# A change to a kernel

A Trainium2 kernel in raw Bass. Each change is traced through the code before it is run; then its result is given, and at the end why.

## The inputs

From the reference program:

~~~python
D_MODEL = 1024
BATCH = 1
SEQ = 256
DEPTH = 2
D_CONV_A = 512
CONV_A_WIDTH = 3
D_CONV_B = 512
CONV_B_WIDTH = 31
N_HEADS = 16
HEAD_DIM = 64
D_ATTN = N_HEADS * HEAD_DIM
BLOCK_Q = 128
N_GROUPS = 4
EXPERTS_PER_GROUP = 8
N_EXPERTS = N_GROUPS * EXPERTS_PER_GROUP
TOP_K = 2
D_EXPERT = 512
ROW_CHUNK = 256
LN_EPS = 1e-5
DEEPNORM_ALPHA = (2 * DEPTH) ** 0.25
DEEPNORM_BETA = (8 * DEPTH) ** -0.25
N_EVEN = (DEPTH + 1) // 2
N_ODD = DEPTH // 2
D_IN_EVEN = 3 * D_CONV_A + 2 * D_CONV_B
D_MIX_EVEN = D_CONV_A + D_CONV_B
N_HEADS_2 = D_MODEL // HEAD_DIM
MOBA_HEADS = N_HEADS_2 // 2
DIL_HEADS = N_HEADS_2 - MOBA_HEADS
MOBA_BLOCK = 256
MOBA_TOPK = 3
MOBA_QCHUNK = 16
DIL_PAIRS = ((128, 1), (512, 4), (2048, 16))
DIL_BLOCK = 128
NSA_HEADS = N_HEADS_2
NSA_GROUPS = 4
NSA_HPG = NSA_HEADS // NSA_GROUPS
NSA_CMP_LEN = 32
NSA_CMP_STRIDE = 16
NSA_CMP_HIDDEN = 2 * HEAD_DIM
NSA_SEL_BLOCK = 64
NSA_SEL_TOPN = 16
NSA_WINDOW = 512
NSA_WIN_BLOCK = 128
NSA_QCHUNK = 32
def setup_inputs(seed=0):
    out = dict(first_inputs(seed))
    for name, value in second_inputs(seed + 1).items():
        if name != "x":
            out[name + "_2"] = value
    return out
def setup_inputs(seed=0):
    import zlib
    import numpy as np
    out = dict(_drawn_inputs(seed))
    spreads = {}
    factors = {'even_conv_b_bias': 4.733,
     'even_norm_b_b': 8.0,
     'router_group_b': 8.0,
     'router_expert_b': 7.54,
     'norm_mix_2': 8.0,
     'norm_ffn_2': 5.122,
     'norm_ple_2': 200.0,
     'qn_moba_2': 8.0,
     'kn_moba_2': 8.0,
     'qn_dil_2': 8.0,
     'kn_dil_2': 8.0,
     'qn_nsa_2': 8.0,
     'kn_cmp_2': 88.179,
     'kn_slc_2': 8.0,
     'kn_win_2': 8.0,
     'cmp_k_pos_2': 8.0,
     'cmp_k_b1_2': 64.0,
     'cmp_k_b2_2': 170.788,
     'cmp_v_pos_2': 23.47,
     'cmp_v_b1_2': 200.0,
     'cmp_v_b2_2': 64.0}
    for name, (base, spread) in spreads.items():
        noise = np.random.default_rng([zlib.crc32(name.encode()), seed]).standard_normal(out[name].shape)
        drawn = base * np.exp(spread * noise) if base else spread * noise
        out[name] = jnp.asarray(drawn.astype(out[name].dtype))
    for name, factor in factors.items():
        out[name] = (out[name] * factor).astype(out[name].dtype)
    return out
~~~

## The kernel

This version passes the check below. Parts that the changes do not touch are left out, as marked.

~~~python
from contextlib import ExitStack
import numpy as np
import concourse.bass as bass
from concourse import mybir
F32 = mybir.dt.float32
I32 = mybir.dt.int32
U32 = mybir.dt.uint32
F32R = mybir.dt.float32r
ALU = mybir.AluOpType
ACT = mybir.ActivationFunctionType
AX = mybir.AxisListType
P = 128
S = 256
D = 1024
DC = D // P
NT = S // P
DEPTH = 2
NE = 32
NG = 4
F_E = 512
NH = 16
HD = 64
FFN = 2816
FC = FFN // P
NCMP = 15
ALPHA = (2 * DEPTH) ** 0.25
LN_EPS = 1e-5
RMS_EPS = 1e-6
NEG = -1e30
BIG = 3e38
WIN = 32
W2 = 2 * WIN
NOV = S * 2 // WIN - 1
SLOTS = 2 * S
YR = NE * WIN
# ... lines 36 to 91 left out
class Queue:
    def __init__(self, sem):
        self.sem, self.n, self.items, self.seen = sem, 0, [], {}
    def wait(self, *toks):
        for t in toks:
# ... lines 97 to 102 left out
            if self.seen.get(sem.name, 0) < v:
                self.seen[sem.name] = v
                self.items.append(("wait", sem, v))
    def op(self, fn, *toks):
        self.wait(*toks)
        self.n += 1
        self.items.append(("inc", fn, self.sem, 1))
        return self.sem, self.n
# ... lines 111 to 117 left out
    def last(self):
        return (self.sem, self.n) if self.n else None
# ... lines 120 to 145 left out
def kernel_body(nc, I, out):
    ctx = ExitStack()
    with ctx:
# ... lines 149 to 154 left out
        X = sb("X", [P, NT, D])
        XHL = sb("XHL", [P, 2, DC, S], F32R)
        XH, XL = XHL[:, 0, :, :], XHL[:, 1, :, :]
        R = sb("R", [P, NT, D])
# ... lines 159 to 168 left out
        yi = sb("yi", [P, 2 * NT], U32)
        ps = [ctx.enter_context(nc.psum_tensor(f"ps{i}", [P, 512], F32)) for i in range(8)]
        ys = nc.dram_tensor("ys", [YR + SLOTS + WIN, D], F32, kind="Internal").ap()
        tv = nc.dram_tensor("tv", [2, NH, 384], F32, kind="Internal").ap()
        PE, DV, AC, PL = (Queue(sem(n)) for n in ("s_pe", "s_dve", "s_act", "s_pool"))
# ... lines 174 to 179 left out
        c_yg = [Counter(sem(f"s_yg{i}")) for i in range(NT)]
# ... lines 181 to 185 left out
        def C(name, rows=P):
            a, b = CONST_COLS[name]
            return cst[0:rows, a:b]
        ident, ones = C("ident"), C("ones")
# ... lines 190 to 195 left out
        class Area:
            def __init__(self):
                self.at = self.at_r = 0
            def take(self, *shape):
                v = arena[:, self.at:self.at + int(np.prod(shape))]
                self.at += int(np.prod(shape))
                assert self.at <= AW, self.at
                return shaped(v, shape)
# ... lines 204 to 215 left out
        def stage():
            toks = [q.last() for q in (PE, DV, AC, PL)]
# ... lines 218 to 223 left out
        free = [None] * 8
        loads = []
        pieces = []
        def load(*parts, split=True):
            n = len(loads)
            loads.append({"parts": parts, "released": None, "arrived": [c_ring[n % NRING].next(16) for _ in parts][-1]})
# ... lines 230 to 237 left out
        def prepare(k):
# ... lines 239 to 241 left out
            t = AC.op(lambda e: e.activation(hi, src, ACT.Copy), arrived(n), piece_free.get(k - NB))
# ... lines 243 to 262 left out
        def cols(w, c0):
            for r in (0, 512):
                load((lambda s: s.rearrange("p (c n) -> p c n", c=4), w[r:r + 512, c0:c0 + 512].rearrange("(c p) n -> p c n", p=P)))
        def cols256(w, c0):
            load((lambda s: s.rearrange("p (c n) -> p c n", c=8), w[:, c0:c0 + 256].rearrange("(c p) n -> p c n", p=P)))
        def plan_loads():
# ... lines 269 to 272 left out
            for c0 in (512, 1024, 0):
                for i in range(2):
                    cols256(w, c0 + 256 * i)
# ... lines 276 to 278 left out
            for c0 in range(0, 2048, 256):
                cols256(w, c0)
            rows(w[:, 2048:3072], 0, 1024)
            rows(I["odd_w_o"][0], 0, 1024)
            moe_loads(1)
            for i in range(DEPTH):
                if i == 0:
                    for c0 in range(0, 3072, 512):
                        cols(I["w_in_ab_2"][0], c0)
# ... lines 288 to 303 stand in the diff
                    if j < FC // 2:
                        cols256(I["w_ffn_gate_2"][i], 256 * j)
                        cols256(I["w_ffn_up_2"][i], 256 * j)
                    if j:
                        rows(I["w_ffn_down_2"][i], 256 * (j - 1), 256)
# ... lines 309 to 322 left out
        def transposed(src, toks):
            done = []
            for tt in range(NT):
                for h in range(2):
                    b = 2 * tt + h
                    bank = ps[b]
                    for q in range(4):
                        o, i = bank[:, q * P:q * P + P], src[:, tt, (4 * h + q) * P:(4 * h + q) * P + P]
                        fn = lambda e, o=o, i=i: e.transpose(o, i, ident)
# ... lines 332 to 337 left out
                    k = AC.op(lambda e, oh=oh, i=i: e.activation(oh, i, ACT.Copy), t)
# ... lines 339 to 342 left out
        def part(src, hi, lo, toks):
            t = AC.op(lambda e: e.activation(hi, src, ACT.Copy), toks)
            return DV.op(lambda e: e.tensor_tensor(lo, src, hi.bitcast(F32), ALU.subtract), t)
        def by_tokens(lhs, n_chunks, banks, toks, chunks, c0=0):
            for c in range(c0, c0 + n_chunks):
# ... lines 348 to 350 left out
                for tt in range(NT):
                    for l, w, first, last in ((lh, wl, True, False), (lh, wh, False, False), (ll, wh, False, True)):
                        for h in range(2):
                            b = banks[2 * tt + h]
                            if c == 0:
                                PE.wait(free[b])
                            fn = lambda e, b=b, l=l[:, tt * P:tt * P + P], w=w[:, h * 512:h * 512 + 512], a=c == 0 and first, z=c == chunks - 1 and last: e.matmul(
                                ps[b][:, :], l, w, start=a, stop=z)
                            if last and ((tt == 1 and h == 1) or c == chunks - 1):
# ... lines 360 to 363 left out
            return [done[b] for b in banks]
        def small_product(w, n, bank, out, toks, dst):
            PE.wait(toks, free[bank])
            for c in range(DC):
                fn = lambda e, c=c: e.matmul(ps[bank][0:2 * n, :], w[:, c, :], XHL[:, :, c, :], start=(c == 0), stop=(c == DC - 1))
                if c < DC - 1:
                    PE.quiet(fn)
                else:
                    t = PE.op(fn)
            t = AC.op(lambda e: e.activation(dst[0:2 * n, :], ps[bank][0:2 * n, :], ACT.Copy), t)
            free[bank] = [t]
            for tt in range(NT):
                for h in (1, 0):
                    at = h * S + tt * P
                    fn = lambda e, tt=tt, h=h, at=at: e.matmul(out[:, tt, :], dst[0:2 * n, at:at + P], C(f"fold{n}", 2 * n), start=(h == 1), stop=(h == 0))
                    if tt and not h:
                        return PE.op(fn)
                    PE.quiet(fn, t)
        def by_channels(n_out, banks, toks, first=()):
            for hf in range(2):
# ... lines 384 to 386 left out
                for i in range(n_out):
                    PE.wait(free[banks[i]])
# ... lines 389 to 402 left out
        def by_token_cols(groups, toks):
            for q in range(4):
                wh, wl, tok, k = next_piece()
                PE.wait(tok, toks)
                wh, wl = (v.rearrange("p (c n) -> p c n", c=2) for v in (wh, wl))
                for tt in range(NT):
                    for c0, n, banks in groups:
                        PE.wait(free[banks[tt]] if q == 0 else None)
                    for c in range(2):
                        x, rows_ = 2 * q + c, slice(tt * P, tt * P + P)
                        for l, w, first, last in ((XH, wl, True, False), (XH, wh, False, False), (XL, wh, False, True)):
                            for c0, n, banks in groups:
                                b = banks[tt]
                                fn = lambda e, b=b, l=l[:, x, rows_], w=w[:, c, c0:c0 + n], n=n, a=x == 0 and first, z=x == 7 and last: e.matmul(
                                    ps[b][:, 0:n], l, w, start=a, stop=z)
                                if last and (c == 1):
                                    t = done[b] = PE.op(fn)
                                else:
                                    PE.quiet(fn)
                piece_free[k] = t
            return [[done[b] for b in banks] for _, _, banks in groups]
# ... lines 424 to 441 left out
        def layer_norm(toks, gb):
            ks, res = {}, []
# ... lines 444 to 459 left out
        def rms_to(toks, g, after=None):
            gb = load_rows(g)
            res = []
            ss = nst[:, 0, 0:NT]
            ks = [AC.op(lambda e, tt=tt: e.activation(R[:, tt, :], X[:, tt, :], ACT.Square, accum_out=ss[:, tt:tt + 1]), of_tile(toks, tt), after)
# ... lines 465 to 477 left out
        hg = sb("hg", [P, 8])
# ... lines 479 to 494 left out
        def table_of(func):
            AC.op(lambda e: e.activation(dummy[:, 1:2], dummy[:, 0:1], func), k_dummy, AC.last())
# ... lines 497 to 518 left out
        def conv_mixer():
            kx = transposed(X, k_x * 2)
            A = stage()
# ... lines 522 to 528 left out
            kg = []
            for j in range(2):
                tv_ = by_channels(2, (4, 5), kx)
# ... lines 532 to 596 left out
            for tap in range(3):
                t2 = []
# ... lines 599 to 625 left out
            ks = [AC.op(lambda e, i=i: e.activation(yb[:, i, :], gc[:, i, :], ACT.Silu, scale=cw[:, i, 35:36], bias=cw[:, i, 36:37]), t)
                  for i in range(4)]
            free[4], free[5] = [kd], [t]
            ks = part(yb, yh[:, 4:8, :], yl[:, 4:8, :], ks)
# ... lines 630 to 632 left out
        def moe(layer, toks):
            kx = transposed(X, toks)
            A = stage()
            rb = rbt[:, layer, :]
            XsT = A.take(DC, SLOTS + WIN)
            Yg = XsT.rearrange("p c s -> p (c s)")[:, 0:2 * NT * D].rearrange("p (a b) -> p a b", b=D)
# ... lines 639 to 660 left out
            goh, gt, gi = S_(NT, NG), S_(NT, NG), S_(NT)
# ... lines 662 to 693 left out
            for tt in range(NT):
                fn = lambda e, tt=tt: e.matmul(szT, M[:, tt, :], ones, start=(tt == 0), stop=(tt == 1))
                if tt:
                    ksT = PE.op(fn)
# ... lines 698 to 710 left out
            t0 = V(lambda e: e.tensor_copy(size, sz), kr)
# ... lines 712 to 740 left out
            w2, wt = S_(NT), S_(2, NT)
            def rest_of_routing():
# ... lines 743 to 745 left out
                t2 = V(lambda e: e.tensor_scalar(wt[:, 0, :], w2, 1.0, None, ALU.add), ka2)
# ... lines 747 to 749 left out
                k_wt = V(lambda e: e.tensor_tensor(wt[:, 1, :], wt[:, 0, :], w2, ALU.mult), t)
# ... lines 751 to 771 left out
                c_ = V(lambda e: e.tensor_tensor(pk, pk, er, ALU.subtract), a, k_pm)
                c_ = V(lambda e: e.tensor_scalar(pk, pk, float(YR), None, ALU.add), c_)
                c_ = V(lambda e: e.tensor_tensor(pk, pk, far, ALU.mult), c_, b)
                yield
                c_ = V(lambda e: e.tensor_tensor(er, er, pk, ALU.add), c_)
                k_yi = V(lambda e: e.tensor_copy(yi[:, :].rearrange("p (a b) -> p a b", b=NT), er), c_)
# ... lines 778 to 803 left out
            y_done = [None, None]
            xe_done = {}
            def gather(e_):
                ap = oi[0:1, e_:e_ + 1]
                PL.wait(k_oi, k_xs, kz, up_done.get(e_ - 2))
# ... lines 809 to 838 left out
            usb_done, turned, split_done, sil_done, down_done = {}, {}, {}, {}, {}
            def turn(e_):
                i = e_ % 2
                tb = ps[TB][:, 0:8 * WIN].rearrange("p (m c n) -> p m c n", m=2, c=4)
                PE.wait(usb_done[e_], free[TB])
                for m in range(2):
                    for f in range(4):
                        at = m * F_E + f * P
                        fn = lambda e, m=m, f=f, at=at: e.matmul(tb[:, m, f, :], usb[i][0:W2, at:at + P], C("fold", W2), start=True, stop=True)
                        if m and f == 3:
                            turned[e_] = PE.op(fn)
                        else:
                            PE.quiet(fn)
                t = AC.op(lambda e: e.activation(sil[i], tb[:, 0, :, :], ACT.Silu), turned[e_], sil_done.get(e_ - 2))
                t = sil_done[e_] = DV.op(lambda e: e.tensor_tensor(hh[i], sil[i], tb[:, 1, :, :], ALU.mult), t, split_done.get(e_ - 2))
                free[TB] = [t]
                split_done[e_] = part(hh[i], hT[i][:, :, 0:WIN], hT[i][:, :, WIN:W2], [t, down_done.get(e_ - 2)])
            def down(e_):
                i = e_ % 2
                PE.wait(split_done[e_])
                for f in range(4):
# ... lines 860 to 863 left out
                    for w, last in ((wl, False), (wh, True)):
                        for h in range(2):
                            fn = lambda e, f=f, h=h, w=w, last=last: e.matmul(ps[YB[h]][0:W2, :], hT[i][:, f, :], w[:, h * 512:h * 512 + 512],
                                                                              start=(f == 0 and not last), stop=(f == 3 and last))
                            if last and h:
# ... lines 869 to 872 left out
                ks = []
                for h in range(2):
                    k = AC.op(lambda e, h=h: e.activation(low[h][0:WIN, :], ps[YB[h]][WIN:W2, :], ACT.Copy), t, low_free[h])
                    k = low_free[h] = DV.op(lambda e, h=h: e.tensor_tensor(ysb[i][0:WIN, h * 512:h * 512 + 512], low[h][0:WIN, :], ps[YB[h]][0:WIN, :], ALU.add), k, y_done[i])
                    free[YB[h]] = [k]
                    ks.append(k)
                y_done[i] = PL.dma(lambda e: e.dma_start(ys[e_ * WIN:e_ * WIN + WIN, :], ysb[i][0:WIN, :]), c_y[i], ks)
            low_free = [None, None]
            free[TB] = [k_lg]
            free[5] = free[6] = [k_st, t0, tp]
            slices, late = rest_of_routing(), None
            gather(0)
            for e_ in range(NE + 1):
# ... lines 886 to 891 left out
                if e_ >= 1:
                    turn(e_ - 1)
# ... lines 894 to 899 left out
            k_wt, k_yi, k_ofl, k_al = late
# ... lines 901 to 909 left out
            first = [q.last() for q in (PE, AC, DV, PL)] + [t for t in y_done]
# ... lines 911 to 914 left out
            for k in range(NOV):
                sap, eap = oi[0:1, NE + k:NE + k + 1], oi[0:1, NE + NOV + k:NE + NOV + k + 1]
                def pick(e, sap=sap):
                    r = e.value_load(sap, min_val=0, max_val=SLOTS)
                    return e.tensor_copy(xo, XsT[:, :, bass.ds(r, WIN)])
                tx = bg.bump(pick, ov["pool"], t_pe)
                def piece(c, t_free):
                    def fn(e, c=c, eap=eap):
# ... lines 923 to 925 left out
                        src = w[bass.ds(r, 1), r0:r0 + P, :].rearrange("o p n -> p (o n)")
# ... lines 927 to 936 left out
                for f in range(4):
                    tt_ = bp.bump(lambda e, f=f: e.transpose(tb[:, f, :], ho[0:WIN, f * P:f * P + P], ident[0:WIN, 0:WIN]), ov["pe"], tm)
# ... lines 939 to 944 left out
                for h in range(2):
                    te = ba.bump(lambda e, h=h: e.activation(yo[0:WIN, h * 512:h * 512 + 512], ps[YB[h]][0:WIN, :], ACT.Copy), ov["act"], t_pe, t_y)
                def put(e, sap=sap):
                    r = e.value_load(sap, min_val=0, max_val=SLOTS)
                    return e.dma_start(ys[bass.ds(r + YR, WIN), :], yo[0:WIN, :])
                t_y = ba.dma(put, ov["y"], te)
                bp.wait(te)
# ... lines 952 to 964 stand in the diff
                                                                       ALU.mult, ALU.add), t))
            return r
        sp_branch = {}
        def stick(toks):
            kx = transposed(X, toks)
            A = stage()
            qT, kT, oh, ol = A.take(8, S), A.take(8, S), A.take_r(8, S), A.take_r(8, S)
            zb = [A.take(2, 384) for _ in range(5)]
            tb = [A.take(2, 384) for _ in range(5)]
            V = R
            k_q = {}
            for j in range(8):
                b = (4 + 2 * (j % 2), 5 + 2 * (j % 2))
                ts = by_channels(2, b, kx)
                for h in range(2):
                    i = 2 * (j % 4) + h
                    o = ps[b[h]][:, 0:S]
                    if j < 4:
                        k = AC.op(lambda e, i=i, o=o: e.activation(qT[:, i, :], o, ACT.Copy, scale=float(HD ** -0.5)), ts[h])
                    else:
                        k = DV.op(lambda e, i=i, o=o: e.tensor_copy(kT[:, i, :], o), ts[h])
# ... lines 986 to 990 left out
            for tt in range(NT):
                for h in range(2):
                    b = 2 * tt + h
                    o = V[:, tt, h * 512:h * 512 + 512]
                    if h:
                        t = AC.op(lambda e, b=b, o=o: e.activation(o, ps[b][:, :], ACT.Copy), k[b])
# ... lines 997 to 1000 left out
            strict, suffix = C("strict"), C("suffix")
            zk, done_a, sp, ta, ko = {}, {}, {}, {}, []
            def score(p):
                u, k = p % 5, []
                for h in range(2):
                    b, r = 2 * (p % 2) + h, slice(HD * h, HD * h + HD)
                    PE.wait(free[b], k_q[0, p], k_q[1, p])
                    PE.quiet(lambda e, b=b, r=r: e.matmul(ps[b][:, 0:S], kT[r, p, 0:P], qT[r, p, :], start=True, stop=True))
                    t = PE.op(lambda e, b=b, r=r: e.matmul(ps[b][:, S:384], kT[r, p, P:S], qT[r, p, P:S], start=True, stop=True))
                    k.append(DV.op(lambda e, b=b, u=u, h=h: e.tensor_tensor(zb[u][:, h, :], ps[b][:, 0:384], strict, ALU.add), t, done_a.get(p - 5)))
                    free[b] = k[-1:]
                t = AC.op(lambda e: e.activation(tb[u], zb[u], ACT.Abs), k)
                t = AC.op(lambda e: e.activation(tb[u], tb[u], ACT.Exp, scale=-1.0), t)
                zk[p] = AC.op(lambda e: e.activation(tb[u], tb[u], ACT.Ln, bias=1.0), t)
# ... lines 1015 to 1017 left out
            def attend(p):
# ... lines 1019 to 1026 left out
                ta[p] = AC.op(lambda e: e.activation(zb[u], zb[u], ACT.Exp), k)
            def weigh(p):
                u, b = p % 5, 6 + p % 2
                PE.wait(ta[p], kv, free[b])
                for h in range(2):
                    hh = 2 * p + h
                    r = slice(HD * h, HD * h + HD)
                    PE.quiet(lambda e, h=h, r=r, hh=hh, b=b: e.matmul(ps[b][r, 0:S], V[:, 0, hh * HD:hh * HD + HD], zb[u][:, h, 0:S], start=True, stop=False))
                    t = PE.op(lambda e, h=h, r=r, hh=hh, b=b: e.matmul(ps[b][r, P:S], V[:, 1, hh * HD:hh * HD + HD], zb[u][:, h, S:384], start=False, stop=True))
                done_a[p] = t
                k = part(ps[b][:, 0:S], oh[:, p, :], ol[:, p, :], t)
# ... lines 1038 to 1050 left out
            return residual([0, 1, 2, 3], k, ALPHA, R)
        def head_norm(width, gain, scale, dst, banks, tbanks, work, toks):
            nh = width // HD
            ss, res = S_(NT, nh), []
            if scale != 1.0:
                g2 = S_(1)
# ... lines 1057 to 1087 stand in the diff
            for tt in range(NT):
                b, o = banks[tt], dst(tt)
                k = DV.op(lambda e, b=b, o=o: e.tensor_copy(o, ps[b][:, 0:width]), toks[tt])
                free[b] = [k]
                res.append(k)
            return res
        def bias_loader(bias, db, heads, which):
            used = {}
            tok = {}
            def fetch(p):
                a, kind = heads(p), which(p)
                b = bias[p % 3]
                base = (kind * NH + a) * 384
                PL.wait(used.get(p - 3))
                for lo, n in ((0, P), (P, S)):
                    src = bass.AP(tv.tensor, base, [[1, P], [db * 384, 2], [1, n]])
                    tok[p] = PL.dma(lambda e, b=b, lo=lo, n=n, src=src: e.dma_start(b[:, :, lo:lo + n], src), c_bias[p % 3])
            return fetch, tok, used
        def softmaxes(n_jobs, job, turned_to, scr, pT, stats):
            work, scr_free, pT_free = {}, {}, {}
            def scores(n):
# ... lines 1109 to 1112 left out
                k = DV.op(lambda e: e.tensor_tensor(s_, ps[b][:, 0:384], j["bias"][:, ::-1], ALU.add), t, j["biased"], scr_free.get(n - 4))
                free[b] = [k]
                j["done"](k)
                w = work[n] = {"sum": sm}
                if n >= 1:
                    inverse(n - 1)
                k1 = DV.op(lambda e: e.tensor_reduce(mx[:, 1:2], s_[:, 0:S], AX.X, ALU.max, negate=True), k)
                if n >= 1:
                    scale(n - 1, 0)
                k0 = DV.op(lambda e: e.tensor_reduce(mx[:, 0:1], s_[:, S:384], AX.X, ALU.max, negate=True), k)
                if n >= 1:
                    scale(n - 1, 1)
                w["exp"] = [AC.op(lambda e: e.activation(s_[:, 0:S], s_[:, 0:S], ACT.Exp, bias=mx[:, 1:2], accum_out=sm[:, 1:2]), k1),
                            AC.op(lambda e: e.activation(s_[:, S:384], s_[:, S:384], ACT.Exp, bias=mx[:, 0:1], accum_out=sm[:, 0:1]), k0)]
                w["gate"], w["scr"] = j["gate"], s_
            def inverse(n):
                w = work[n]
                sm = w["sum"]
                k = DV.op(lambda e: e.reciprocal(sm, sm), w["exp"])
# ... lines 1132 to 1134 left out
            def scale(n, tile):
                w = work[n]
# ... lines 1137 to 1139 left out
            def turn(n):
                w, b = work[n], 4 + n % 2
                s_ = w["scr"]
                PE.wait(w["scaled"], free[b])
                PE.quiet(lambda e: e.transpose(ps[b][:, 0:P], s_[:, S:384], ident))
                PE.quiet(lambda e: e.transpose(ps[b][:, P:S], s_[:, 0:P], ident))
# ... lines 1146 to 1154 stand in the diff
                    scores(n)
                elif n == n_jobs:
                    inverse(n - 1)
                    scale(n - 1, 0)
                    scale(n - 1, 1)
        def out_and_residual(oh, ol, toks):
            k = by_tokens(lambda c: (oh[:, c, :], ol[:, c, :]), 8, [0, 1, 2, 3], toks, 8)
            return residual([0, 1, 2, 3], k, 1.0, X)
        def mixer_ab(toks):
            kr = rms_to(toks, I["norm_mix_2"][0])
            kx = transposed(R, kr)
# ... lines 1166 to 1172 stand in the diff
            stats = [(S_(2), S_(2)) for _ in range(4)]
            fetch, k_bias, b_used = bias_loader(bias, 1, lambda p: 2 * p, lambda p: 0 if p < 4 else 1)
# ... lines 1175 to 1187 stand in the diff
                r = slice(HD * h, HD * h + HD)
                def done_(k):
                    if h:
                        b_used[p] = k
                        if p + 3 < 8:
                            fetch(p + 3)
                return {"q": qT[r, p, :], "k": kT[r, p, :], "ready": kq[p // 4] + kk[p // 4], "bias": bias[p % 3][:, h, :],
                        "biased": k_bias[p], "done": done_, "gate": None}
            def weigh(n, pT_, k):
                p, h = n // 2, n % 2
                b = 6 + p % 2
                r = slice(HD * h, HD * h + HD)
                PE.wait(k, kv[p // 4], free[b] if h == 0 else None)
                PE.quiet(lambda e: e.matmul(ps[b][r, 0:S], V[:, 0, n * HD:n * HD + HD], pT_[:, 0:S], start=True, stop=False))
                t = PE.op(lambda e: e.matmul(ps[b][r, P:S], V[:, 1, n * HD:n * HD + HD], pT_[:, S:384], start=False, stop=True))
                if h:
                    k = part(ps[b][:, 0:S], oh[:, p, :], ol[:, p, :], t)
# ... lines 1205 to 1207 left out
            softmaxes(NH, job, weigh, scr, pT, stats)
            return out_and_residual(oh, ol, ko)
        def mixer_nsa(toks):
            kr = rms_to(toks, I["norm_mix_2"][1])
            kx = transposed(R, kr)
            A = stage()
            qT, oh, ol = A.take(8, S), A.take_r(8, S), A.take_r(8, S)
            early, ksT, kwT = A.take(2 * 5 * S), A.take(2, S), A.take(2, S)
            kvs_ = [shaped(early[:, 5 * S * j:5 * S * j + 5 * S], (5, S)) for j in range(2)]
            Vs, Vw = A.take(NT, S), A.take(NT, S)
            bias = [A.take(2, 384) for _ in range(3)]
            work = [A.take(768) for _ in range(2)]
            scr = [work[i // 2][:, 384 * (i % 2):384 * (i % 2) + 384] for i in range(4)]
            pT = [early[:, 384 * i:384 * i + 384] for i in range(4)]
            gw = A.take(DC, 48)
            gwhl, gsb = A.take_r(DC, 96), work[0][:, 0:512]
            cmp_ = A.take(227)
            w2, posT, cb = cmp_[:, 0:192], cmp_[:, 192:224], S_(8)
            b2b = A.take(HD)
            hidk, hidv = A.take(60), A.take(60)
            hidr = shaped(early[:, 2016:2528], (4, P))
            kcT = A.take(60)
            sq60, rs60 = A.take(60), A.take(60)
            vcr = A.take(4, HD)
            pc = R[:, 0, :].rearrange("p (a b) -> p a b", b=32)
            cs = shaped(early[:, 1536:2016], (NT * NH, NCMP))
            pcT = R[:, 1, :].rearrange("p (a b) -> p a b", b=S)
            gt = S_(NT, 48)
            stats = [(S_(2), S_(2)) for _ in range(4)]
            fetch, k_bias, b_used = bias_loader(bias, 4, lambda i: (i // 4) * 8 + i % 4, lambda i: 0)
            for p in range(3):
                fetch(p)
# ... lines 1240 to 1250 stand in the diff
                z = PL.op(lambda e, v=v: e.memset(v[:, 4, :], 0.0), PL.last())
                z2 = PL.op(lambda e, v=v: e.memset(v[HD:P, 0:4, S - 16:S], 0.0), z, k_kvc[j - 1][-1:])
                k_kvc[j] += [z2, PL.op(lambda e, v=v, j=j: e.tensor_copy(v[:, 4, 0:16], posT[:, 16 * j:16 * j + 16]), z2, k_sm)]
                ts = by_channels(2, (2, 3), kx)
                for h in range(2):
                    bank = ps[2 + h]
                    for gg in range(2):
                        g, r = 2 * h + gg, slice(HD * gg, HD * gg + HD)
                        a = AC.op(lambda e, v=v, g=g, r=r, bank=bank: e.activation(v[0:HD, g, :], bank[r, 0:S], ACT.Copy), ts[h])
# ... lines 1260 to 1277 stand in the diff
                b = 3 - j
                w1 = ring[:, n % NRING, :].rearrange("p (l c) -> p l c", c=P)
                o = ps[b][:, 0:75].rearrange("p (g c) -> p g c", c=NCMP)
                for l in range(16):
                    rhs = kvs_[j][:, :, l:l + 225:16]
                    t = PE.op(lambda e, l=l, w1=w1, rhs=rhs, o=o: e.matmul(o, w1[:, l, :], rhs, start=(l == 0), stop=(l == 15)),
                              arrived(n), k_kvc[j], free[b])
                loads[n]["released"] = t
                kb = DV.op(lambda e, j=j, b=b: e.tensor_tensor(cb[:, 4 + j:5 + j], ps[b][:, 60:61], cb[:, j:j + 1], ALU.add), t, k_cb)
# ... lines 1287 to 1309 stand in the diff
                    g = h // 4
                    par, i, gi = g % 2, (g // 2) * 4 + h % 4, g
# ... lines 1312 to 1318 stand in the diff
            by_par = lambda v, tt, par: v[:, tt * NH:tt * NH + NH, :].rearrange("p (a b j) c -> p a b j c", b=2, j=4)[:, :, par, :, :]
            for tt in range(NT):
                for par in range(2):
                    bt = btab[:, tt, :, :].rearrange("p c (a b j) -> p a b j c", b=2, j=4)[:, :, par, :, :]
                    k.append(DV.op(lambda e, tt=tt, par=par, bt=bt: e.tensor_tensor(by_par(cs, tt, par), by_par(cp[par], tt, par), bt, ALU.add), t))
            free[2] = free[3] = k
            t = DV.op(lambda e: e.tensor_reduce(cm, cs, AX.X, ALU.max), k)
            t = DV.op(lambda e: e.tensor_scalar(cm, cm, NEG / 10, None, ALU.max), t)
            t = DV.op(lambda e: e.tensor_tensor(cs, cs, b3(cm), ALU.subtract), t)
            t = AC.op(lambda e: e.activation(cs, cs, ACT.Exp), t)
            t = DV.op(lambda e: e.tensor_reduce(cl, cs, AX.X, ALU.add), t)
            t = DV.op(lambda e: e.tensor_scalar(cl, cl, 1e-30, None, ALU.max), t)
            t = DV.op(lambda e: e.reciprocal(cl, cl), t)
            g3 = gt.rearrange("p t (h b) -> p t h b", b=3)
# ... lines 1333 to 1347 stand in the diff
                r = slice(HD * par, HD * par + HD)
                h = (i // 4) * 8 + par * 4 + i % 4
                kt, ktok = ((ksT, ks), (kwT, kw))[br]
                def done_(k):
                    if par and br:
# ... lines 1353 to 1355 left out
                return {"q": qT[r, i, :], "k": kt[r, i // 4, :], "ready": kq[i // 4] + ktok, "bias": bias[i % 3][:, par, :],
                        "biased": k_bias[i], "done": done_, "gate": g3[:, :, h, 1 + br]}
            def weigh(n, pT_, k):
                i, par, br = n // 4, n // 2 % 2, n % 2
                g = (i // 4) * 2 + par
# ... lines 1361 to 1366 stand in the diff
                    q = slice(32 * hi, 32 * hi + 32)
                    PE.quiet(lambda e: e.matmul(ps[b][r, 0:S], vcr[q, g, :], pcT[q, g, :], start=True, stop=False), k_pc, k_vc)
                PE.quiet(lambda e: e.matmul(ps[b][r, 0:S], vv[:, 0, g * HD:g * HD + HD], pT_[:, 0:S], start=False, stop=False))
                t = PE.op(lambda e: e.matmul(ps[b][r, P:S], vv[:, 1, g * HD:g * HD + HD], pT_[:, S:384], start=False, stop=(br == 1)))
                if par and br:
                    k = part(ps[b][:, 0:S], oh[:, i, :], ol[:, i, :], t)
# ... lines 1373 to 1375 left out
            softmaxes(32, job, weigh, scr, pT, stats)
            return out_and_residual(oh, ol, ko)
        def swiglu(layer, toks):
            kr = rms_to(toks, I["norm_ffn_2"][layer])
            kx = transposed(R, kr)
            A = stage()
            hh, hl = [A.take_r(2, S) for _ in range(2)], [A.take_r(2, S) for _ in range(2)]
            sil = [A.take(2, S) for _ in range(2)]
            prod = [A.take(2, S) for _ in range(2)]
            kh, ka, used = {}, {}, [None, None]
            for j in range(FC // 2 + 1):
                i = j % 2
                if j < FC // 2:
                    tg = by_channels(2, (4, 5), kx)
                    tu = by_channels(2, (6, 7), kx)
                    a = []
                    for h in range(2):
                        a.append(AC.op(lambda e, i=i, h=h: e.activation(sil[i][:, h, :], ps[4 + h][:, 0:S], ACT.Silu), tg[h], ka.get(j - 2)))
                        free[4 + h] = [a[h]]
                    for h in range(2):
                        k = DV.op(lambda e, i=i, h=h: e.tensor_tensor(prod[i][:, h, :], sil[i][:, h, :], ps[6 + h][:, 0:S], ALU.mult), a[h], tu[h], kh.get(j - 2))
                        free[6 + h] = [k]
                    ka[j] = k
                if j >= 1:
                    o = 1 - i
                    k = by_tokens(lambda c: (hh[o][:, c % 2, :], hl[o][:, c % 2, :]), 2, [0, 1, 2, 3], kh[j - 1], FC, 2 * (j - 1))
                    used[o] = PE.last()
                if j < FC // 2:
                    kh[j] = part(prod[i], hh[i], hl[i], [ka[j], used[i]])
            return residual([0, 1, 2, 3], k, 1.0, X)
        def ple(layer, toks):
            kr = rms_to(toks, I["norm_ple_2"][layer])
            kx = transposed(R, kr)
            A = stage()
            G = A.take(NT, D)
            pf, ph, pl_ = A.take(2, S), A.take_r(2, S), A.take_r(2, S)
            kp = PL.dma(lambda e: e.dma_start(pf, I["p_2"][layer].rearrange("(c p) n -> p c n", p=P)), c_sm)
            kp = part(pf, ph, pl_, kp)
            k = by_tokens(lambda c: (XH[:, c, :], XL[:, c, :]), 8, [4, 5, 6, 7], kx, 8)
            ka = []
            for tt in range(NT):
                for h in range(2):
                    b = 4 + 2 * tt + h
                    ka.append(AC.op(lambda e, tt=tt, h=h, b=b: e.activation(G[:, tt, h * 512:h * 512 + 512], ps[b][:, :], ACT.Sigmoid), k[2 * tt + h]))
# ... lines 1420 to 1422 left out
            for tt in range(NT):
                for h in range(2):
# ... lines 1425 to 1428 left out
                    r.append(DV.op(lambda e, tt=tt, sl=sl: e.tensor_tensor(X[:, tt, sl], X[:, tt, sl], G[:, tt, sl], ALU.add), t))
# ... lines 1430 to 1511 left out
~~~

## The check

Each version is built for the chip and then run in the instruction-level simulator with its race detector on. The run must end, and the outputs must be finite and agree with the reference within bounds. A version can fail by a data race, a semaphore race, a deadlock, NaN or inf, wrong values, a read of memory that it has not written, or a refusal by the build. The simulator fills memory that was never written with NaN and refuses most reads of bytes that still belong to an earlier tile.

## Change 1, to the kernel above

~~~diff
--- before.py
+++ after.py
@@ -288,16 +288,15 @@
                     wo = I["w_out_ab_2"][0]
                 else:
                     w = I["w_in_nsa_2"][0]
-                    for c0 in (0, 512):
-                        cols(w, c0)
                     for c0 in (1024, 1280):
                         cols256(w, c0)
-                    for c0 in (1536, 2048):
-                        cols(w, c0)
+                    cols(w, 0)
                     for name in ("cmp_k_w1_2", "cmp_v_w1_2"):
                         src = I[name][0].rearrange("(l d) c -> d l c", d=HD)
                         load(*((lambda s, h=h: s[HD * h:HD * h + HD, :].rearrange("p (l c) -> p l c", c=P), src[:, 16 * h:16 * h + 16, :])
                                for h in range(2)), split=False)
+                    for c0 in (512, 1536, 2048):
+                        cols(w, c0)
                     wo = I["w_out_nsa_2"][0]
                 rows(wo, 0, 1024)
                 for j in range(FC // 2 + 1):
@@ -952,13 +951,12 @@
             for q in (bp, ba, bv, bg):
                 q.wait(t_y)
             sp_branch[layer] = (k_ofl, some, bs)
-            r = []
+            r, before_ = [], [k_yi, y_done, PE.last(), DV.last(), AC.last()]
             for tt in range(NT):
                 for k in range(2):
                     j = k * NT + tt
                     k_yg = PL.dma(lambda e, j=j: e.indirect_dma_start(
-                        Yg[:, j, :], None, ys, bass.IndirectOffsetOnAxis(ap=yi[:, j:j + 1], axis=0)), c_yg[tt],
-                        k_yi, y_done, PE.last(), DV.last(), AC.last())
+                        Yg[:, j, :], None, ys, bass.IndirectOffsetOnAxis(ap=yi[:, j:j + 1], axis=0)), c_yg[tt], before_)
                 t = DV.op(lambda e, tt=tt: e.scalar_tensor_tensor(R[:, tt, :], Yg[:, tt, :], wt[:, 0, tt:tt + 1], R[:, tt, :], ALU.mult, ALU.add),
                           k_yg, k_wt, k_al)
                 r.append(DV.op(lambda e, tt=tt: e.scalar_tensor_tensor(R[:, tt, :], Yg[:, NT + tt, :], wt[:, 1, tt:tt + 1], R[:, tt, :],
@@ -1057,31 +1055,29 @@
                 kg = DV.op(lambda e: e.tensor_scalar(g2, gain, float(scale), None, ALU.mult))
             else:
                 g2, kg = gain, None
-            for tt in range(NT):
-                b = banks[tt]
-                t = toks[tt]
-                wk = work[tt]
-                k = AC.op(lambda e, b=b, wk=wk: e.activation(wk[:, 0:width], ps[b][:, 0:width], ACT.Square), t, wfree.get(id(wk)))
-                k = DV.op(lambda e, tt=tt, wk=wk: e.tensor_reduce(ss[:, tt, :], wk[:, 0:width].rearrange("p (h d) -> p h d", d=HD), AX.X, ALU.add), k)
-                k = DV.op(lambda e, tt=tt: e.tensor_scalar(ss[:, tt, :], ss[:, tt, :], 1.0 / HD, RMS_EPS, ALU.mult, ALU.add), k)
-                k = AC.op(lambda e, tt=tt: e.activation(ss[:, tt, :], ss[:, tt, :], ACT.Sqrt), k)
-                k = DV.op(lambda e, tt=tt: e.reciprocal(ss[:, tt, :], ss[:, tt, :]), k)
-                k = DV.op(lambda e, tt=tt, b=b, wk=wk: e.tensor_tensor(
-                    wk[:, 0:width].rearrange("p (h d) -> p h d", d=HD), ps[b][:, 0:width].rearrange("p (h d) -> p h d", d=HD),
-                    ss[:, tt, :].unsqueeze(2).to_broadcast([P, nh, HD]), ALU.mult), k)
-                free[b] = [k]
-                tb_ = tbanks[tt]
-                for i in range(width // P):
-                    fn = lambda e, i=i, tb_=tb_, wk=wk: e.transpose(ps[tb_][:, i * P:i * P + P], wk[:, i * P:i * P + P], ident)
-                    t2 = PE.op(fn, k, free[tb_])
-                wfree[id(wk)] = t2
-                m = width // P
-                o = dst[:, :, tt * P:tt * P + P]
-                i_ = ps[tb_][:, 0:width].rearrange("p (i t) -> p i t", t=P)
-                k = AC.op(lambda e, o=o, i_=i_: e.activation(o, i_, ACT.Copy, scale=g2), t2, kg)
-                free[tb_] = [k]
-                res.append(k)
-            return res
+            heads = lambda v: v[:, 0:width].rearrange("p (h d) -> p h d", d=HD)
+            two = range(NT)
+            k = [AC.op(lambda e, tt=tt: e.activation(work[tt][:, 0:width], ps[banks[tt]][:, 0:width], ACT.Square), toks[tt], wfree.get(id(work[tt]))) for tt in two]
+            k = [DV.op(lambda e, tt=tt: e.tensor_reduce(ss[:, tt, :], heads(work[tt]), AX.X, ALU.add), k[tt]) for tt in two]
+            k = [DV.op(lambda e, tt=tt: e.tensor_scalar(ss[:, tt, :], ss[:, tt, :], 1.0 / HD, RMS_EPS, ALU.mult, ALU.add), k[tt]) for tt in two]
+            k = [AC.op(lambda e, tt=tt: e.activation(ss[:, tt, :], ss[:, tt, :], ACT.Sqrt), k[tt]) for tt in two]
+            k = [DV.op(lambda e, tt=tt: e.reciprocal(ss[:, tt, :], ss[:, tt, :]), k[tt]) for tt in two]
+            k = [DV.op(lambda e, tt=tt: e.tensor_tensor(heads(work[tt]), heads(ps[banks[tt]]), ss[:, tt, :].unsqueeze(2).to_broadcast([P, nh, HD]), ALU.mult), k[tt])
+                 for tt in two]
+            for tt in two:
+                free[banks[tt]] = [k[tt]]
+            def turn():
+                for tt in two:
+                    b, wk = tbanks[tt], work[tt]
+                    for i in range(width // P):
+                        t = PE.op(lambda e, i=i, b=b, wk=wk: e.transpose(ps[b][:, i * P:i * P + P], wk[:, i * P:i * P + P], ident), k[tt], free[b])
+                    wfree[id(wk)] = t
+                    o = dst[:, :, tt * P:tt * P + P]
+                    i_ = ps[b][:, 0:width].rearrange("p (i t) -> p i t", t=P)
+                    kt = AC.op(lambda e, o=o, i_=i_: e.activation(o, i_, ACT.Copy, scale=g2), t, kg)
+                    free[b] = [kt]
+                    res.append(kt)
+            return res, turn
         wfree = {}
         def copied(width, dst, banks, toks):
             res = []
@@ -1146,9 +1142,9 @@
                 t = scr_free[n] = PE.op(lambda e: e.transpose(ps[b][:, S:384], s_[:, P:S], ident))
                 w["turned"] = AC.op(lambda e: e.activation(pT[n % 4], ps[b][:, 0:384], ACT.Copy), t, pT_free.get(n - 4))
                 free[b] = [w["turned"]]
-            for n in range(n_jobs + 4):
-                if n >= 4:
-                    pT_free[n - 4] = turned_to(n - 4, pT[(n - 4) % 4], work[n - 4]["turned"])
+            for n in range(n_jobs + 5):
+                if n >= 5:
+                    pT_free[n - 5] = turned_to(n - 5, pT[(n - 5) % 4], work[n - 5]["turned"])
                 if 3 <= n < n_jobs + 3:
                     turn(n - 3)
                 if n < n_jobs:
@@ -1166,7 +1162,7 @@
             A = stage()
             qT, kT, oh, ol = A.take(8, S), A.take(8, S), A.take_r(8, S), A.take_r(8, S)
             V = R
-            work = [A.take(512) for _ in range(2)]
+            work = [A.take(512) for _ in range(4)]
             bias = [A.take(2, 384) for _ in range(3)]
             scr = [A.take(384) for _ in range(4)]
             pT = [A.take(384) for _ in range(4)]
@@ -1175,13 +1171,19 @@
             for p in range(3):
                 fetch(p)
             kq, kk, kv = {}, {}, {}
+            turn = None
             for a in range(2):
                 t, = by_token_cols([(0, 512, (4, 5))], kx)
-                kq[a] = head_norm(512, hg[:, 2 * a:2 * a + 1], HD ** -0.5, qT[:, 4 * a:4 * a + 4, :], (4, 5), (6, 7), work, t)
+                if turn:
+                    turn()
+                kq[a], turn = head_norm(512, hg[:, 2 * a:2 * a + 1], HD ** -0.5, qT[:, 4 * a:4 * a + 4, :], (4, 5), (6, 7), work[0:2], t)
                 t, = by_token_cols([(0, 512, (0, 1))], kx)
-                kk[a] = head_norm(512, hg[:, 2 * a + 1:2 * a + 2], 1.0, kT[:, 4 * a:4 * a + 4, :], (0, 1), (6, 7), work, t)
+                turn()
+                kk[a], turn = head_norm(512, hg[:, 2 * a + 1:2 * a + 2], 1.0, kT[:, 4 * a:4 * a + 4, :], (0, 1), (6, 7), work[2:4], t)
                 t, = by_token_cols([(0, 512, (2, 3))], kx)
                 kv[a] = copied(512, lambda tt, a=a: V[:, tt, 512 * a:512 * a + 512], (2, 3), t)
+            turn()
+            table_of(ACT.Exp)
             ko = []
             def job(n):
                 p, h = n // 2, n % 2
@@ -1240,11 +1242,9 @@
             PL.dma(lambda e: e.dma_start(gw, I["w_in_nsa_2"][0][:, 2560:2608].rearrange("(c p) n -> p c n", p=P)), c_sm)
             PL.dma(lambda e: e.dma_start(cmp_, I["cmp_small"]), c_sm)
             k_sm = PL.dma(lambda e: e.dma_start(b2b, I["cmp_v_b2_2"][0].partition_broadcast(P)), c_sm)
-            kq = []
-            for a in range(2):
-                b = (4, 5) if a == 0 else (0, 1)
-                t, = by_token_cols([(0, 512, b)], kx)
-                kq.append(head_norm(512, hg[:, 4:5], HD ** -0.5, qT[:, 4 * a:4 * a + 4, :], b, (6, 7), work, t))
+            k_cb = DV.op(lambda e: e.tensor_copy(cb[:, 0:3], cmp_[:, 224:227]), k_sm)
+            kg = part(gw, gwhl[:, :, 0:48], gwhl[:, :, 48:96], k_sm)
+            work2 = [R[:, tt, 0:512] for tt in range(NT)]
             k_kvc = [[], []]
             for j in range(2):
                 v = kvs_[j]
@@ -1260,18 +1260,8 @@
                         k = DV.op(lambda e, v=v, g=g, r=r, bank=bank: e.tensor_copy(v[HD:P, g, 0:S - 16], bank[r, 16:S]), a)
                     free[2 + h] = [k]
                     k_kvc[j].append(k)
-            t, tv_ = by_token_cols([(0, 256, (4, 5)), (256, 256, (0, 1))], kx)
-            ks = head_norm(256, hg[:, 6:7], 1.0, ksT, (4, 5), (6, 7), work, t)
-            kvs = copied(256, lambda tt: Vs[:, tt, :], (0, 1), tv_)
-            t, tv_ = by_token_cols([(0, 256, (2, 3)), (256, 256, (0, 1))], kx)
-            kw = head_norm(256, hg[:, 7:8], 1.0, kwT, (2, 3), (6, 7), work, t)
-            kvw = copied(256, lambda tt: Vw[:, tt, :], (0, 1), tv_)
-            k_cb = DV.op(lambda e: e.tensor_copy(cb[:, 0:3], cmp_[:, 224:227]), k_sm)
-            gp_ = ps[2][:, 0:96].rearrange("p (t n) -> p t n", t=NT)
-            kg = part(gw, gwhl[:, :, 0:48], gwhl[:, :, 48:96], k_sm)
-            t = small_product(gwhl, 48, 3, gp_, [kx, kg, free[2]], gsb)
-            k_gt = AC.op(lambda e: e.activation(gt, gp_, ACT.Sigmoid), t)
-            free[2] = [k_gt]
+            t, = by_token_cols([(0, 512, (4, 5))], kx)
+            kq0, turn = head_norm(512, hg[:, 4:5], HD ** -0.5, qT[:, 0:4, :], (4, 5), (6, 7), work, t)
             hid_k = []
             for j in range(2):
                 n, = raw_slots(1)
@@ -1287,23 +1277,39 @@
                 hid = (hidk, hidv)[j]
                 hid_k.append(AC.op(lambda e, j=j, b=b, hid=hid: e.activation(hid, ps[b][:, 0:60], ACT.Gelu_apprx_tanh, bias=cb[:, 4 + j:5 + j]), kb))
                 free[b] = [hid_k[-1]]
-            t = PE.op(lambda e: e.matmul(ps[0][:, 0:60], w2[:, 0:P], hidk, start=True, stop=True), hid_k[0], free[0], k_sm)
-            t = kraw = AC.op(lambda e: e.activation(kcT, ps[0][:, 0:60], ACT.Identity, bias=cb[:, 2:3]), t)
-            t = AC.op(lambda e: e.activation(sq60, kcT, ACT.Square), t)
-            t = PE.op(lambda e: e.matmul(ps[0][:, 64:124], C("halves"), sq60, start=True, stop=True), t)
-            t = DV.op(lambda e: e.tensor_scalar(rs60, ps[0][:, 64:124], 1.0 / HD, RMS_EPS, ALU.mult, ALU.add), t)
+            t, = by_token_cols([(0, 512, (0, 1))], kx)
+            turn()
+            kq1, turn = head_norm(512, hg[:, 4:5], HD ** -0.5, qT[:, 4:8, :], (0, 1), (6, 7), work2, t)
+            t = PE.op(lambda e: e.matmul(ps[2][:, 0:60], w2[:, 0:P], hidk, start=True, stop=True), hid_k[0], free[2], k_sm)
+            t = kraw = AC.op(lambda e: e.activation(kcT, ps[2][:, 0:60], ACT.Identity, bias=cb[:, 2:3]), t)
+            k_sq = AC.op(lambda e: e.activation(sq60, kcT, ACT.Square), t)
+            t0 = DV.op(lambda e: e.memset(hidr, 0.0), hid_k[1])
+            h4 = hidr.rearrange("p g (i c) -> p g i c", i=4)[:, :, :, 0:NCMP]
+            k_hr = DV.op(lambda e: e.tensor_copy(h4, hidv.rearrange("p (g c) -> p g c", c=NCMP).unsqueeze(2).to_broadcast([P, 4, 4, NCMP])), t0, hid_k[1])
+            gp_ = ps[5][:, 0:96].rearrange("p (t n) -> p t n", t=NT)
+            t = small_product(gwhl, 48, 3, gp_, [kx, kg, free[5]], gsb)
+            k_gt = AC.op(lambda e: e.activation(gt, gp_, ACT.Sigmoid), t)
+            free[5] = [k_gt]
+            t, tv_ = by_token_cols([(0, 256, (4, 5)), (256, 256, (0, 1))], kx)
+            turn()
+            ks, turn = head_norm(256, hg[:, 6:7], 1.0, ksT, (4, 5), (6, 7), work, t)
+            kvs = copied(256, lambda tt: Vs[:, tt, :], (0, 1), tv_)
+            t = PE.op(lambda e: e.matmul(ps[2][:, 64:124], C("halves"), sq60, start=True, stop=True), k_sq)
+            t = DV.op(lambda e: e.tensor_scalar(rs60, ps[2][:, 64:124], 1.0 / HD, RMS_EPS, ALU.mult, ALU.add), t)
+            free[2] = [t]
             t = AC.op(lambda e: e.activation(rs60, rs60, ACT.Sqrt), t)
             t = DV.op(lambda e: e.reciprocal(rs60, rs60), t)
             k_kc = DV.op(lambda e: e.scalar_tensor_tensor(kcT, kcT, hg[:, 5:6], rs60, ALU.mult, ALU.mult), t, kraw)
-            free[0] = [t]
-            t0 = DV.op(lambda e: e.memset(hidr, 0.0), hid_k[1])
-            h4 = hidr.rearrange("p g (i c) -> p g i c", i=4)[:, :, :, 0:NCMP]
-            t = DV.op(lambda e: e.tensor_copy(h4, hidv.rearrange("p (g c) -> p g c", c=NCMP).unsqueeze(2).to_broadcast([P, 4, 4, NCMP])), t0, hid_k[1])
-            vp = ps[1][:, 0:256].rearrange("p (g d) -> p g d", d=HD)
+            vp = ps[3][:, 0:256].rearrange("p (g d) -> p g d", d=HD)
             for g in range(4):
-                t2 = PE.op(lambda e, g=g: e.matmul(vp[:, g, :], hidr[:, g, :], w2[:, 128:192], start=True, stop=True), t, free[1])
+                t2 = PE.op(lambda e, g=g: e.matmul(vp[:, g, :], hidr[:, g, :], w2[:, 128:192], start=True, stop=True), k_hr, free[3])
             k_vc = DV.op(lambda e: e.tensor_tensor(vcr, vp, b2b.unsqueeze(1).to_broadcast([P, 4, HD]), ALU.add), t2, k_sm)
-            free[1] = [k_vc]
+            free[3] = [k_vc]
+            t, tv_ = by_token_cols([(0, 256, (4, 5)), (256, 256, (0, 1))], kx)
+            turn()
+            kw, turn = head_norm(256, hg[:, 7:8], 1.0, kwT, (4, 5), (6, 7), work, t)
+            kvw = copied(256, lambda tt: Vw[:, tt, :], (0, 1), tv_)
+            kq = [kq0, kq1]
             cp = [ps[2 + par][:, 0:NT * NH * NCMP].rearrange("p (a c) -> p a c", c=NCMP) for par in range(2)]
             for tt in range(NT):
                 for h in range(NH):
@@ -1312,7 +1318,7 @@
                     r = slice(HD * par, HD * par + HD)
                     t = PE.op(lambda e, tt=tt, h=h, par=par, r=r, i=i, gi=gi: e.matmul(
                         cp[par][:, tt * NH + h, :], qT[r, i, tt * P:tt * P + P], kcT[r, gi * NCMP:gi * NCMP + NCMP], start=True, stop=True),
-                        free[2], free[3], k_kc, kq)
+                        free[2], free[3], k_kc, kq0, kq1)
             cm, cl = S_(NT * NH), S_(NT * NH)
             b3 = lambda v: v.unsqueeze(2).to_broadcast([P, NT * NH, NCMP])
             k = []
@@ -1333,15 +1339,17 @@
             t = DV.op(lambda e: e.tensor_tensor(cl.rearrange("p (t h) -> p t h", t=NT), cl.rearrange("p (t h) -> p t h", t=NT), g3[:, :, :, 0], ALU.mult), t, k_gt)
             t0 = DV.op(lambda e: e.memset(pc, 0.0))
             kpc = DV.op(lambda e: e.tensor_tensor(pc[:, :, 0:NCMP], cs, b3(cl), ALU.mult), t, t0)
+            turn()
             k_pc = []
-            for g in range(4):
-                b = g % 2
-                for tt in range(NT):
-                    i_ = pc[:, tt * NH + 4 * g:tt * NH + 4 * g + 4, :].rearrange("p a b -> p (a b)")
-                    t = PE.op(lambda e, b=b, tt=tt, i_=i_: e.transpose(ps[b][:, tt * P:tt * P + P], i_, ident), kpc, free[b])
-                k = DV.op(lambda e, b=b, g=g: e.tensor_copy(pcT[:, g, :], ps[b][:, 0:S]), t)
-                free[b] = [k]
-                k_pc.append(k)
+            def turn_compressed():
+                for g in range(4):
+                    b = 6 + g % 2
+                    for tt in range(NT):
+                        i_ = pc[:, tt * NH + 4 * g:tt * NH + 4 * g + 4, :].rearrange("p a b -> p (a b)")
+                        t = PE.op(lambda e, b=b, tt=tt, i_=i_: e.transpose(ps[b][:, tt * P:tt * P + P], i_, ident), kpc, free[b])
+                    k = DV.op(lambda e, b=b, g=g: e.tensor_copy(pcT[:, g, :], ps[b][:, 0:S]), t)
+                    free[b] = [k]
+                    k_pc.append(k)
             ko = []
             def job(n):
                 i, par, br = n // 4, n // 2 % 2, n % 2
@@ -1361,6 +1369,8 @@
                 b = 6 + i % 2
                 r = slice(HD * par, HD * par + HD)
                 vv, vt = ((Vs, kvs), (Vw, kvw))[br]
+                if n == 0:
+                    turn_compressed()
                 PE.wait(k, vt, free[b] if par == 0 and br == 0 else None)
                 if br == 0:
                     hi = i % 4
~~~

### Trace

1. Hunks in order.
   - `plan_loads`: the layer 1 weight order becomes 1024, 1280, 0, `cmp_k_w1_2`, `cmp_v_w1_2`, 512, 1536, 2048 (ring slots).
   - `moe`: the gather waits are captured once in `before_` (`Yg`, `ys`, `c_yg`).
   - `head_norm`: both tiles go stage by stage, and the transposes move into a returned `turn` (`work`, `wfree`, banks 6 and 7, `dst`).
   - `softmaxes`: the lag to `turned_to` goes from 4 to 5 (`pT`).
   - `mixer_ab`: four `work` buffers, delayed `turn()`, one `table_of`.
   - `mixer_nsa`: reordered; `k_cb` and `kg` move early, `work2` lies in `R`, compressed keys and values use banks 2 and 3, and gates use banks 3 and 5.
   - `cp` waits name `kq0, kq1`.
   - `kw`'s `turn()` moves behind `kpc`; `turn_compressed` runs at `n == 0` in banks 6 and 7.

2. Does the load order match consumption? `by_channels(2, (2, 3), kx)` runs twice and takes 1024 and 1280. `by_token_cols([(0, 512, (4, 5))], kx)` takes four pieces of two chunks, which is the two loads of `cols(w, 0)`. The two `raw_slots(1)` take the `cmp` weights. Bank pair (0, 1) takes 512, then 1536 with its two 256 groups, then 2048. The orders agree. Could ring lookahead deadlock? The raw loads sat between a `cols` pair and further split loads before, and they still do. The body of `prepare` is partly left out. The printed order preserves the neighbourhood: two full-size loads in front, full-size split loads behind.

3. MoE gathers. For `tt=0`, j=0 and 2; for `tt=1`, j=1 and 3. The old form made the second pair wait for tile 0's accumulation. Does a gather into `Yg[:, 1, :]` or `Yg[:, 3, :]` meet a reader? Tile 0 reads only `Yg[:, tt, :]` and `Yg[:, NT + tt, :]`, slots 0 and 2. Earlier users of the `XsT` bytes are in `before_`, with the values the first gather had before. Nested lists are already used in `[kx, kg, free[2]]`, so `y_done` inside `before_` is no new form. Each `c_yg[tt]` takes two DMAs and the wait is on the last token, the full sum. Closed.

4. `head_norm`. Tile chain: Square, reduce, scale, Sqrt, reciprocal, product, each waiting on `k[tt]` of its own tile. `free[banks[tt]] = [k[tt]]` names the last PSUM reader, and Square is ordered before it through the chain. `turn` captures the final `k`, `work`, `g2` and `kg`. `res` is filled only when `turn()` runs, so every list must be filled before a reader takes it, and `wfree` must be set before the buffer is rewritten.

5. `mixer_ab`. a=0: kq uses `work[0:2]`, is turned after the (0, 1) product, then kk uses `work[2:4]`. a=1: kk is turned after the (4, 5) product, and kq rewrites `work[0:2]`, whose `wfree` came from the earlier turn. The last kk is turned after the loop, before any `job` builds `kq[p // 4] + kk[p // 4]`. Slicing a list keeps the same element objects, so `id(wk)` matches. `table_of` writes `dummy` behind `AC.last()`.
   Space: the fp32 takes are 4096+2048+2304+1536+1536 = 11520 columns. `mixer_nsa` takes 2048+2560+1024+1024+2304+1536+384+227+64+120+60+120+256 = 11727 from the same `take`, and its `take_r` is also larger (4864 against 4096). So 11520 fits.

6. Softmax lag. At iteration n, `turned_to(n-5)` precedes `turn(n-3)`, which writes `pT[(n-3) % 4]` and waits for `pT_free.get(n-7)`. Trip 7: `turned_to(2)`, then turn(4) writes slot 0 and needs `pT_free[0]`, set at trip 5. Is a missing entry possible? Entries up to n-5 exist, so n-7 does. For 32 jobs, n reaches 36 and `turned_to(31)` runs. `work[n - 5]["turned"]` was set at trip n-2. `scr_free[n-4]` still comes from trip n-1. Closed.

7. NSA buffers. kq0 uses `work` and is turned after the second product. `gsb` is `work[0][:, 0:512]`: the ScalarE copy in `small_product` waits for a PE token later than kq0's transposes, and the Trainium skill says matmuls complete in program order. ks's Square on `work[0]` waits for a product issued after the fold matmuls that read `gsb`. ks is turned before kw rewrites `work`. kw's turn precedes all `scores`, whose DVE writes to `scr` wait for later PE matmuls.
   `work2` in `R`: the Square waits for PE tokens behind the transposes that read `R`.

8. Could `memset(pc, 0.0)`, which carries no token, overwrite `R[:, 0, :]` while kq1's transposes read it? DVE has already taken `cs` additions that wait on `t`, the last `cp` matmul, issued after kq1's `turn()`. DVE is strict FIFO and holds that wait in front. `pcT` in `R[:, 1, :]` is later still. The memset to `kpc` order is carried by `t0`. Closed.

9. `early`. `hidr` is 2016:2528, inside `kvs_[1]` (1280:2560). Its memset waits for `hid_k[1]`, behind the j=1 matmuls. `cs` is 1536:2016, disjoint from `hidr` and from `pT` (0:1536). Its writes follow the `cp` matmuls. Closed.

10. Banks.
   - The hidden layers use 3 then 2, each behind `free[b]`.
   - Bank 2: the key matmul waits for `free[2]` (`hid_k[1]`). `free[2]` is not set after `kraw`; does the `halves` matmul race it? It waits for `k_sq`, which is later on ScalarE than `kraw` and consumes its output. `free[2]` is then the DVE reader.
   - Bank 3: `small_product` waits for `hid_k[0]` and sets `free[3]`; `vp` waits for that and leaves `k_vc`.
   - Bank 5: the gate output waits for kq0's last DVE read and leaves `k_gt`, which the ks product waits for. The two fold groups finish one after the other, so no open group loses its bits.
   - Banks 0 and 1: kq1's product frees them before kvs, and `copied` frees them before kvw.
   - `cp` waits for `free[2]`, `free[3]`, `k_kc`, and both filled q lists.

11. `turn_compressed` runs inside `weigh` at n=0, before `PE.wait(k, vt, free[b] ...)`. It waits for kw's ScalarE copies through `free[6]` and `free[7]`. g=0 and 2 use bank 6, g=1 and 3 bank 7. The following wait reads the updated `free[6]`; bank 7 is taken at i=1 behind its own value. `k_pc` is full when the `pcT` matmul names it. Could DVE and PE form a cycle? Each wait names an instruction already placed in its queue, so none points forward.

12. New names and early readers. `k_cb` and `kg` wait for `k_sm`, the last token of the three `c_sm` DMAs. `k_hr` waits for `t0` and `hid_k[1]`. `kcT` is rewritten after `k_sq` read it, through the `halves` chain. `kw` is filled before `job` reads `ktok`. All operands are existing kinds: fp32 PSUM writes, and no GpSimd access to PSUM.

13. Weighing. No fault is found. The riskiest new access is `work2` in `R` beside the untokened `memset(pc, 0.0)`, closed by the DVE waits on the `cp` matmuls. Next is bank 2 without a fresh `free[2]`, closed by the wait on `k_sq`. Residual doubt lies in the unprinted ring and `raw_slots` code. The forecast is a pass.

Verdict before the run: it passes the check (chance of passing: 88 in 100).

### Result

The version passed the check.

## Why change 1 passed

A near version failed with a data race:

~~~text
RaceCondition: Single-core race (core 0)
WRITE(R) without proper synchronization with prior op READ(R) which is PE instruction #7592, but this WRITE is only synchronized with PE instructions through #7591.
Prior Instruction I-29885 :  PE Matmult wait:S[s_act]>=1674 out=[dt.float32@ps6_set:[[512, 128], [1, 128]]] in=[dt.float32@cst_set:[[1735, 128], [1, 128]], dt.float32@R_set:[[2048, 128], [1, 128]]] start_tensor_calc=True stop_tensor_calc=True is_transpose=True tile_size=(128, 128) tile_position=(0, 0)  update:S[s_pe]++1
Current Instruction I-16104 : DVE Memset out=[dt.float32@R_set:[[2048, 128], [1, 1024]]] mode=Const constant=0  update:S[s_dve]++1
~~~

From that version to this one:

~~~diff
--- before.py
+++ after.py
@@ -1308,5 +1308,5 @@
             t, tv_ = by_token_cols([(0, 256, (4, 5)), (256, 256, (0, 1))], kx)
             turn()
-            kw, turn = head_norm(256, hg[:, 7:8], 1.0, kwT, (4, 5), (6, 7), work2, t)
+            kw, turn = head_norm(256, hg[:, 7:8], 1.0, kwT, (4, 5), (6, 7), work, t)
             kvw = copied(256, lambda tt: Vw[:, tt, :], (0, 1), tv_)
             kq = [kq0, kq1]
~~~

The weakest place is `R[:, 0, :]`. `work2` puts kq1's normalised values there, and `t0 = DV.op(lambda e: e.memset(pc, 0.0))` later overwrites it with no token of its own. It holds because kq1's `turn()` is issued before the `cp` matmuls. DVE has already waited on the last of these in the `cs` additions. TensorE matmuls complete in program order (the Trainium skill, TensorE page), so kq1's transposes have finished reading.

The last head_norm, kw, is different: its `turn()` stands after the memset. The line `kw, turn = head_norm(256, hg[:, 7:8], 1.0, kwT, (4, 5), (6, 7), work, t)` keeps its values in the arena, so the memset cannot touch them.

The near version has `work2` in that line. Its message names a transpose from `R` into `ps6`, PE #7592, against the DVE memset of 1024 columns of `R`, ordered only through #7591. In the code the first transpose of kw's `turn()` is the next counted PE instruction after the last `cp` matmul, so #7591 is likely that matmul. Nothing orders the two accesses, and a memset that came first would put zeros into `kwT`.

The deciding rule, from the code and message: a DVE overwrite must be ordered after every earlier use of the bytes, and of PE's work a wait on the `cp` matmuls covers only what was issued up to them.

The trace in hindsight. The forecast was right. Step 8 decided it: it set the untokened `memset(pc, 0.0)` against kq1's transposes and closed it through the DVE wait on the last `cp` matmul. Step 7 placed kw in `work`, which is the other half, though it never said that kw's later `turn()` would escape that wait had it been in `R`. The recounts agree: 11520 and 11727 fp32 columns, 4864 against 4096 for `take_r`, `hidr` at 2016:2528, `cs` at 1536:2016, last softmax trip 36. Step 2 rested on the left-out bodies of `by_channels`, `prepare` and `raw_slots`; the pass settles that doubt for the simulator. A chip run is not run.

To carry over. When the reads of a scratch buffer are deferred into a closure, check for each call where the closure is finally issued, and whether the next overwrite of those bytes waits on something issued after it.
